# A change to a kernel

A Trainium2 kernel in raw Bass. Each change is traced through the code before it is run; then its result is given, and at the end why.

## The inputs

From the reference program:

~~~python
D_MODEL = 1024
BATCH = 1
SEQ = 256
DEPTH = 1
CHUNK = 64
EPS = 1e-6
LRU_WIDTH = D_MODEL
LRU_HEADS = 8
LRU_HEAD_DIM = LRU_WIDTH // LRU_HEADS
LRU_CONV = 4
LRU_C = 8.0
CONV_WIDTH = D_MODEL
CONV_GROUPS = 8
CONV_K = 3
N_BRANCHES = 2
IN_COLS = 2 * LRU_WIDTH + 3 * CONV_WIDTH + N_BRANCHES * D_MODEL
PEER_HEADS = 8
PEER_NKEYS = 128
PEER_N = PEER_NKEYS * PEER_NKEYS
PEER_DKEY = 256
PEER_HALF = PEER_DKEY // 2
PEER_TOPK = 16
PEER_BLOCK = 128
DEPTH_2 = 2
N_MIXERS = 4
ROPE_THETA = 500000.0
Q_BLOCK = 128
LN_EPS = 1e-5
RMS_EPS = 1e-6
MAX_POS_OFFSET = 4096
DIFF_HEADS = 8
DIFF_HEAD_DIM = 64
FOX_HEADS = 16
FOX_HEAD_DIM = 64
MLA_HEADS = 16
MLA_NOPE = 64
MLA_ROPE = 32
MLA_V = 64
MLA_Q_RANK = 384
MLA_KV_RANK = 256
MOBA_HEADS = 16
MOBA_HEAD_DIM = 64
MOBA_BLOCK = 256
MOBA_TOPK = 3
MOBA_Q_CHUNK = 32
PARTIAL_ROT = 64 // 4
D_FF = 2816
CONV_WIDTH_2 = 3
DEEPNORM_ALPHA = (2 * DEPTH_2) ** 0.25
DEEPNORM_BETA = (8 * DEPTH_2) ** -0.25
_drawn_inputs = setup_inputs
def setup_inputs(seed=0):
    out = dict(first_inputs(seed))
    for name, value in second_inputs(seed + 1).items():
        if name != "x":
            out[name + "_2"] = value
    return out
def setup_inputs(seed=0):
    import zlib
    import numpy as np
    out = dict(_drawn_inputs(seed))
    spreads = {}
    factors = {'b_a': 37.703,
     'b_x': 25.341,
     'diff_lambda_q2_2': 8.0,
     'diff_lambda_k2_2': 8.0,
     'diff_subln_g_2': 86.277,
     'ffn_conv_b_2': 8.0,
     'diff_lambda_q1_2': 64.0,
     'diff_lambda_k1_2': 8.0}
    for name, (base, spread) in spreads.items():
        noise = np.random.default_rng([zlib.crc32(name.encode()), seed]).standard_normal(out[name].shape)
        drawn = base * np.exp(spread * noise) if base else spread * noise
        out[name] = __import__('jax').numpy.asarray(drawn.astype(out[name].dtype))
    for name, factor in factors.items():
        out[name] = (out[name] * factor).astype(out[name].dtype)
    return out
~~~

## The kernel

This version passes the check below. Parts that the changes do not touch are left out, as marked.

~~~python
import math
from contextlib import ExitStack
import numpy as np
import concourse.bass as bass
from concourse import mybir
F32 = mybir.dt.float32
F32R = mybir.dt.float32r
I32 = mybir.dt.int32
U32 = mybir.dt.uint32
ALU = mybir.AluOpType
ACT = mybir.ActivationFunctionType
AX = mybir.AxisListType
SEQ, D = 256, 1024
PARTS = 128
TB = SEQ // PARTS
KC = D // PARTS
HALF = 512
EPS_RMS, EPS_LN = 1e-6, 1e-5
MIX_GROUPS = 7
HEADS, NKEYS, TOPK = 8, 128, 16
D_FF = 2816
FF_CHUNKS = D_FF // PARTS
ALPHA = 4 ** 0.25
LAMBDA_INIT = 0.8 - 0.6 * math.exp(0.0)
SCALE = 64 ** -0.5
MASKED = -1e30
GELU_C, GELU_A = math.sqrt(2.0 / math.pi), 0.044715
TWO_PI_PARTS = (6.28125, 0.0019350051879882812, 3.019916050561733e-07)
ROUND = 1.5 * 2.0 ** 23
G1, CA, CAB, BA, BX, LAM, CB, G2, SP4, NSP4, HBA, HBX = 0, 1, 5, 6, 7, 8, 9, 12, 13, 14, 15, 16
NP = 17
IDENT, PERM, IOTA, FREQ, HSEL = 0, 128, 256, 384, 385
NCONST = 401
EARLY_OF_ROUND = (3, 4, 4, 9)
EARLY = sum(EARLY_OF_ROUND)
LATE = NKEYS - EARLY
ARENA = 32768
class Chain:
    def __init__(self, eng, sem):
        self.eng, self.sem, self.base, self.n = eng, sem, 0, 0
        self.it, self.per = None, 0
    def enter(self, it, per, rounds_before=0):
        self.it, self.per = it, per
        self.start, self.first = self.base + self.n, rounds_before
        self.base, self.n = self.start, 0
    def leave(self, rounds):
        assert self.n == self.per, (self.n, self.per)
        self.base, self.n, self.it = self.start + rounds * self.per, 0, None
    def step(self, ins):
        ins.then_inc(self.sem, 1)
        self.n += 1
        return ins
    def wait(self):
        if self.it is None:
            self.eng.wait_ge(self.sem, self.base + self.n)
        else:
            self.eng.wait_ge(self.sem, (self.it - self.first) * self.per + (self.base + self.n))
    def link(self, ins):
        self.step(ins)
        self.wait()
STREAM = [("mix", 8 * KC), ("mix_out", KC), ("query", 16), ("expert", NKEYS + LATE),
          ("diff_v", KC), ("diff_qk", 16), ("diff_out", KC), ("ffn0", 3 * FF_CHUNKS),
          ("fox_f", 1), ("fox_v", KC), ("fox_qk", 16), ("fox_out", KC), ("ffn1", 3 * FF_CHUNKS)]
TOTAL = sum(n for _, n in STREAM)
RING = 4
def start_of(phase):
    count = 0
    for name, n in STREAM:
        if name == phase:
            return count
        count += n
    raise KeyError(phase)
class Piece:
    def __init__(self, phase, k, it=0, per=0):
        assert per % RING == 0 or isinstance(it, int)
        self.n = (start_of(phase) if phase else 0) + k
        self.it, self.per = it, per
        if isinstance(it, int):
            self.n, self.it, self.per = self.n + it * per, 0, 0
    @property
    def slot(self):
        return self.n % RING
    @property
    def before(self):
        return self.n // RING if isinstance(self.it, int) else self.it * (self.per // RING) + self.n // RING
    @property
    def count(self):
        return self.n // RING + 1 if isinstance(self.it, int) else self.it * (self.per // RING) + (self.n // RING + 1)
    @property
    def loads(self):
        return 16 * self.count if isinstance(self.it, int) else self.it * (16 * self.per // RING) + 16 * (self.n // RING + 1)
    def later(self, k):
        p = Piece(None, 0)
        p.n, p.it, p.per = self.n + k, self.it, self.per
        return p
def piece_u(j, it=0):
    return Piece("expert", j if j < 3 else 2 * j - 2, it, 8)
def piece_v(j, it=0):
    return Piece("expert", 2 * j + 3, it, 8) if j < LATE - 3 else Piece("expert", j + LATE, it, 4)
def piece_gate(l, n, it=0):
    return Piece(f"ffn{l}", 3 * n - 1 if n else 0, it, 12)
def piece_up(l, n, it=0):
    return Piece(f"ffn{l}", 3 * n if n else 1, it, 12)
def piece_out(l, n, it=0):
    return Piece(f"ffn{l}", 3 * n + 4 if n < FF_CHUNKS - 1 else 3 * n + 2, it, 12)
def build(nc, x, w_mix, w_gate, w_out, w_query, keys, u_tab, v_tab, diff_qk, diff_v, diff_out,
# ... lines 107 to 109 left out
    with ctx:
        def sb(name, shape, dt=F32):
            return ctx.enter_context(nc.sbuf_tensor(name, shape, dt))
        def sem(name):
            return ctx.enter_context(nc.semaphore(name))
# ... lines 115 to 128 left out
        ps = ctx.enter_context(nc.psum_tensor("ps", [PARTS, 8 * HALF], F32))
        def bank(b, lo=0, n=HALF):
            return ps[:, b * HALF + lo:b * HALF + lo + n]
        def cols(t, p, lo=0, n=D):
            return t[:, p.slot * D + lo:p.slot * D + lo + n]
        def part(lo, n):
            return arena[:, lo:lo + n]
        def at(t, start, n):
            return t[:, bass.ds(start, n)]
        def chunk_of(t, k):
            return t[:, k * SEQ:(k + 1) * SEQ]
        def weights_of(token, j, j_end):
            return arena[:, :].rearrange("p (j t) -> p j t", t=SEQ)[:, j:j_end, bass.ds(token, 4)].rearrange("p j t -> p t j")
        def coefficients(j, it):
            return coef[j % 2] if j < LATE else at(arena, it * (4 * SEQ) + j * SEQ, SEQ)
        def act_tokens(g):
            return (3,) if g % 2 == 0 else (2, 3)
        def scattered(g):
            return bank(g).rearrange("p (t j) -> p t j", t=4)
        def turned_part(t, n):
            return t[:, :].rearrange("p (c t) -> p c t", c=KC)[:, 4 * (n % 2):4 * (n % 2) + 4, n // 2 * PARTS:(n // 2 + 1) * PARTS]
# ... lines 150 to 171 left out
        M_OUT = 0
# ... lines 173 to 191 left out
        best = part(7744, 64)
        sel = part(7808, 3 * SEQ)
        expsum = part(8576, 32)
        early_u = [part(9216 + D * n, D) for n in range(4)]
# ... lines 196 to 230 left out
        turned_high, xc_high, merged_high, coef_high = (
            sem(n) for n in ("turned_high", "xc_high", "merged_high", "coef_high"))
        xc_low, merged_low, coef_low = (sem(n) for n in ("xc_low", "merged_low", "coef_low"))
        dve_steps, act_steps = sem("dve_steps"), sem("act_steps")
        pool_ready = sem("pool_ready")
# ... lines 236 to 244 left out
        q_ready, score_done, sc_ready, sc_used = (sem(n) for n in ("q_ready", "score_done", "sc_ready", "sc_used"))
        shifted_ready, exp_ready, sel_ready, sel_turned, chosen_ready = (
            sem(n) for n in ("shifted_ready", "exp_ready", "sel_ready", "sel_turned", "chosen_ready"))
        one_hots_ready, act_one_hots_ready = sem("one_hots_ready"), sem("act_one_hots_ready")
        distance_ready, scat_done, w_written = sem("distance_ready"), sem("scat_done"), sem("w_written")
        gelu_ready, coef_ready = sem("gelu_ready"), sem("coef_ready")
        xf_ready, early_done, early_gelu, early_weighed = (
            sem(n) for n in ("xf_ready", "early_done", "early_gelu", "early_weighed"))
        early_loaded = [sem(f"early_loaded{n}") for n in range(4)]
        angle_ready, rope_ready, lamdot_ready, lamexp_ready = (
# ... lines 255 to 264 left out
        def rounds(eng, n, body):
            body(0)
            with eng.Fori(1, n) as it:
                body(it)
        def opening(it):
            return isinstance(it, int) and it == 0
        def following(it, e):
            return (it, 1) if e == 0 else (it + 1, 0)
        GROUP_BANKS = (4, 0, 1, 4)
        def two_left(it):
            return not (isinstance(it, int) and it == HEADS // 2 - 1)
        def all_pairs(eng, body, n=4, chain=None, steps=0):
            body(0, 0)
            body(0, 1)
            with eng.Fori(1, n - 1) as it:
                if chain:
                    chain.enter(it, steps, 1)
                body(it, 0)
                body(it, 1)
            if chain:
                chain.leave(n - 2)
            body(n - 1, 0)
            body(n - 1, 1, last=True)
        def expert_steps(eng, step):
            step(0, 0)
            with eng.Fori(0, (LATE - 4) // 4) as it:
                for j in range(1, 5):
                    step(j, it)
            step(LATE - 3, 0)
            with eng.Fori(0, EARLY // 4) as it:
                for j in range(LATE - 2, LATE + 2):
                    step(j, it)
            for j in range(NKEYS - 2, NKEYS):
                step(j, 0)
        def ffn_steps(eng, step, chain=None, steps=0):
            step(0, 0)
            with eng.Fori(0, 4) as it:
                if chain:
                    chain.enter(it, 4 * steps)
                for n in range(1, 5):
                    step(n, it)
            if chain:
                chain.leave(4)
            for n in range(17, FF_CHUNKS):
                step(n, 0)
        @block.sync
        def _(sp):
            def load(p, src, n=D):
                if not (isinstance(p.before, int) and p.before == 0):
                    sp.wait_ge(slot_low[p.slot], p.before)
                sp.dma_start(cols(raw, p, 0, n), src).then_inc(slot_loaded[p.slot], 16)
            def pick(t, i):
                return t[i] if isinstance(i, int) else t[bass.ds(i, 1)].rearrange("o p n -> (o p) n")
            def mix_round(c):
                for g in range(MIX_GROUPS):
                    if opening(c) and g == 2:
                        sp.dma_start(params[:, :], params_in).then_inc(small_loaded, 16)
                        sp.dma_start(lambdas, lambdas_in.partition_broadcast(PARTS)).then_inc(small_loaded, 16)
                        sp.dma_start(subln[:, :], subln_in.partition_broadcast(PARTS)).then_inc(small_loaded, 16)
                    load(Piece("mix", g, c, 8), pick(w_mix[g], c))
                load(Piece("mix", 7, c, 8), pick(w_gate, c), 2 * PARTS)
            sp.dma_start(h_tok[:, D:2 * D], x[:, 1, :]).then_inc(x_loaded[1], 16)
            rounds(sp, KC, mix_round)
            sp.dma_start(ffn_params[:, :], ffn_params_in).then_inc(ffn_params_loaded, 16)
            sp.dma_start(keysT, keys).then_inc(keys_loaded, 16)
            for k in range(KC):
                load(Piece("mix_out", k), w_out[k])
            p = 0
            for it, early in enumerate(EARLY_OF_ROUND):
                for q in range(4 * it, 4 * it + 4):
                    load(Piece("query", q), w_query[q])
                if it == 3:
                    for j in range(3):
                        load(piece_u(j), u_tab[j])
                if it == 0:
                    sp.wait_ge(merged_ready, KC)
                for p in range(p, p + early):
                    if p >= 4:
                        sp.wait_ge(early_done, p - 3)
                    sp.dma_start(early_u[p % 4], u_tab[LATE + p]).then_inc(early_loaded[p % 4], 16)
                p += 1
                if it == 0:
                    sp.wait_ge(h_ready, TB)
                    sp.dma_start(h_saved, h_tok[:, :]).then_inc(h_kept, 16)
            def expert_step(j, it):
                if j == NKEYS - 2:
                    sp.wait_ge(coef_low, LATE)
                    sp.wait_ge(h_kept, 16)
                    sp.dma_start(h_back, h_saved).then_inc(h_back_loaded, 16)
                    sp.dma_start(rope[:, 0:SEQ].bitcast(I32), positions_in.partition_broadcast(PARTS)).then_inc(pos_loaded, 16)
                    sp.dma_start(mask, mask_in).then_inc(mask_loaded, 16)
                load(piece_v(j, it), pick(v_tab, it * 4 + j))
                if j < LATE - 3:
                    load(piece_u(j + 3, it), pick(u_tab, it * 4 + (j + 3)))
                if opening(it) and j == 0:
                    sp.wait_ge(one_hots_ready, SEQ // 4)
                    sp.wait_ge(act_one_hots_ready, SEQ // 4)
            expert_steps(sp, expert_step)
            def attention_weights(kind, v_src, qk_src, out_src):
                if kind == "fox":
                    load(Piece("fox_f", 0), fox_f)
                for k in range(KC):
                    load(Piece(f"{kind}_v", k), v_src[k])
                with sp.Fori(0, 4) as it:
                    for n in range(4):
                        load(Piece(f"{kind}_qk", n, it, 4), pick(qk_src, it * 4 + n))
                for k in range(KC):
                    load(Piece(f"{kind}_out", k), out_src[k])
            def ffn_weights(l):
                def step(n, it):
                    if n < FF_CHUNKS - 1:
                        load(piece_gate(l, n + 1, it), pick(ffn_in[l], it * 8 + (2 * n + 2)))
                        load(piece_up(l, n + 1, it), pick(ffn_in[l], it * 8 + (2 * n + 3)))
                    load(piece_out(l, n, it), pick(ffn_out[l], it * 4 + n))
                load(piece_gate(l, 0), ffn_in[l][0])
                load(piece_up(l, 0), ffn_in[l][1])
                ffn_steps(sp, step)
            attention_weights("diff", diff_v, diff_qk, diff_out)
            ffn_weights(0)
            attention_weights("fox", fox_v, fox_qk, fox_out)
            ffn_weights(1)
            for b in range(TB):
                sp.wait_ge(normed, 6 * TB + b + 1)
                sp.dma_start(out[:, b, :], h_tok[:, b * D:(b + 1) * D]).then_inc(stored, 16)
            sp.wait_ge(stored, 16 * TB)
        @block.gpsimd
        def _(pool):
            pool.memset(stats[:, :], -0.5).then_inc(pool_ready, 1)
            def inverse_roots(first, last):
                for n in range(TB * first, TB * last):
                    b = slice(n % TB, n % TB + 1)
                    pool.wait_ge(var_ready, n + 1)
                    pool.tensor_tensor(rstd[:, b], var[:, b], halfpow[:, b], ALU.pow).then_inc(rstd_ready, 1)
            pool.wait_ge(pool_ready, 1)
            inverse_roots(0, 3)
            pool.memset(ones256, 1.0).then_inc(pool_ready, 1)
            s = att_sems[0]
            with pool.Fori(0, HEADS) as it:
                pool.wait_ge(s["ovar_ready"], it + 1)
                pool.tensor_tensor(orstd, ovar, halfpow2, ALU.pow).then_inc(s["orstd_ready"], 1)
            inverse_roots(3, 4)
            pool.memset(bias_rows, 0.0).then_inc(pool_ready, 1)
            inverse_roots(4, 7)
        @block.scalar
        def _(a):
            chain = Chain(a, act_steps)
            a.dma_start(h_tok[:, 0:D], x[:, 0, :]).then_inc(x_loaded[0], 16)
            a.dma_start(consts[:, :], consts_in).then_inc(consts_loaded, 16)
            def load_rows(first, n):
                for r in range(n):
                    a.dma_start(rows[:, r * D:(r + 1) * D], rows_in[first + r:first + r + 1, :].partition_broadcast(PARTS)
                                ).then_inc(rows_loaded, 16)
            def sum_squares(k, centred):
                for b in range(TB):
                    if k >= 1:
                        a.wait_ge(h_ready, TB * (k - 1) + b + 1)
                    else:
                        a.wait_ge(x_loaded[b], 16)
                    bias = negmean[:, b:b + 1] if centred else 0.0
                    squares_of_h = tmp if k < 2 else part(15360, TB * D)
                    a.activation(squares_of_h[:, b * D:(b + 1) * D], h_tok[:, b * D:(b + 1) * D], ACT.Square,
                                 bias=bias, accum_out=sumsq[:, b:b + 1]).then_inc(sumsq_ready, 1)
            def take_high(p, n=D):
                a.wait_ge(slot_loaded[p.slot], p.loads)
                if not (isinstance(p.before, int) and p.before == 0):
                    a.wait_ge(slot_done[p.slot], p.before)
                a.activation(cols(high, p, 0, n), cols(raw, p, 0, n), ACT.Copy).then_inc(slot_high[p.slot], 1)
            def ahead(p, n=D):
                if p.n + RING < TOTAL:
                    take_high(p.later(RING), n)
            def evacuate_turned(k, gain=None):
                for n in range(4):
                    a.wait_ge(turned, 4 * k + n + 1)
                    if gain is None:
                        ins = a.activation(turned_part(xh, n), bank(n).rearrange("p (c t) -> p c t", c=4), ACT.Copy)
                    else:
                        for i in range(4):
                            c = 4 * (n % 2) + i
                            ins = a.activation(turned_part(xh, n)[:, i], bank(n, i * PARTS, PARTS), ACT.Copy,
                                               scale=params[:, c * NP + gain:c * NP + gain + 1])
                    ins.then_inc(turned_high, 1)
# ... lines 446 to 453 left out
            a.wait_ge(lam_neg, 1)
            a.activation(part(mx + 4200, KC), part(mx + 4200, KC), ACT.Exp, scale=-1.0).then_inc(lam_exp, 1)
            a.wait_ge(lamdot_ready, 1)
            a.activation(lam2, lam2, ACT.Exp).then_inc(lamexp_ready, 1)
            def take_root(n):
                a.wait_ge(m_ready, n)
                a.activation(root, msq, ACT.Sqrt, scale=0.25).then_inc(root_ready, 1)
            def merged_high_part(c):
                a.wait_ge(merged_ready, c + 1)
                a.activation(chunk_of(xh, c), part(M_OUT + c * SEQ, SEQ), ACT.Copy).then_inc(merged_high, 1)
            def mix_round(c, last=False):
                later = not opening(c)
                piece = [Piece("mix", g, c, 8) for g in range(8)]
                for g in range(3):
                    ahead(piece[g])
                if later:
                    take_root(c)
                    a.wait_ge(cv_done, c)
                a.activation(vb_sb, bank(1, 0, SEQ), ACT.Copy).then_inc(vb_ready, 1)
                a.wait_ge(xc_ready, c + 1)
                if later:
                    a.wait_ge(slot_done[3], piece[7].later(-8).count)
                a.activation(chunk_of(yh, 0), xc, ACT.Copy).then_inc(xc_high, 1)
                ahead(piece[3], 2 * PARTS)
                ahead(piece[4])
                if later:
                    a.wait_ge(ga_used, c)
                a.activation(sq, bank(3, 0, SEQ), ACT.Square).then_inc(sq_ready, 1)
                ahead(piece[5])
                a.wait_ge(inner_ready, c + 1)
                a.activation(tg, inner, ACT.Tanh, scale=GELU_C).then_inc(tg_ready, 1)
                ahead(piece[6])
                if later:
                    a.wait_ge(tm_used, c)
                a.activation(tm, bank(4), ACT.Tanh, scale=0.5).then_inc(tm_ready, 1)
                if last:
                    for k in range(KC - 1):
                        merged_high_part(k)
                ahead(piece[7])
                a.wait_ge(pst_ready, c + 1)
                if later:
                    a.wait_ge(merged_ready, c)
                a.activation(tr, bank(5, 0, SEQ), ACT.Tanh, scale=0.5, bias=pst[:, HBA:HBA + 1])
                a.activation(ti, bank(5, SEQ, SEQ), ACT.Tanh, scale=0.5, bias=pst[:, HBX:HBX + 1]).then_inc(ri_ready, 1)
                a.wait_ge(ri_ready, c + 1)
                a.activation(tt, tr, ACT.Tanh, scale=pst[:, SP4:SP4 + 1], bias=pst[:, SP4:SP4 + 1]).then_inc(tt_ready, 1)
                a.activation(decay, tr, ACT.Exp, scale=pst[:, NSP4:NSP4 + 1],
                             bias=pst[:, NSP4:NSP4 + 1]).then_inc(decay_ready, 1)
            mix_round(0)
            with a.Fori(1, KC - 1) as it:
                mix_round(it)
            mix_round(KC - 1, last=True)
            take_root(KC)
            merged_high_part(KC - 1)
            for c in range(KC):
                ahead(Piece("mix_out", c))
            sum_squares(1, False)
            evacuate_turned(1, G2)
            early = 0
            for it in range(4):
                for q in range(4):
                    p = Piece("query", 4 * it + q)
                    a.wait_ge(slot_done[p.slot], p.count)
                    if it >= 1:
                        a.wait_ge(score_done, it)
                    a.activation(qs[:, q * SEQ:(q + 1) * SEQ], bank(4 + q, 0, SEQ), ACT.Copy).then_inc(q_ready, 1)
                    if 4 * it + q < 15:
                        ahead(p)
                a.wait_ge(score_done, it + 1)
                if it >= 2:
                    a.wait_ge(sc_used, it - 1)
                for b in range(TB):
                    ins = a.activation(sc[it % 2][:, b * HALF:(b + 1) * HALF], bank(2 * (it % 2) + b), ACT.Copy)
                ins.then_inc(sc_ready, 1)
                for early in range(early, early + EARLY_OF_ROUND[it]):
                    a.wait_ge(early_done, early + 1)
                    a.activation(part((LATE + early) * SEQ, SEQ), bank(4 + early % 4, 0, SEQ), ACT.Gelu_apprx_tanh
                                 ).then_inc(early_gelu, 1)
                early += 1
            a.wait_ge(shifted_ready, 1)
            a.activation(sel[:, 0:SEQ], sel[:, 0:SEQ], ACT.Exp).then_inc(exp_ready, 1)
            v0, u0 = piece_v(0), piece_u(0)
            take_high(v0)
            ahead(u0)
            for b in range(2):
                a.wait_ge(sel_turned, b + 1)
                n = (2 - b) * SEQ
                a.activation(chosen[:, b * HALF:b * HALF + n], bank(b, 0, n), ACT.Copy).then_inc(chosen_ready, 1)
            a.activation(minus_weight, bank(0, 0, SEQ), ACT.Copy, scale=-1.0).then_inc(chosen_ready, 1)
            a.wait_ge(chosen_ready, 3)
            def distances(token, g):
                for u in act_tokens(g):
                    ins = a.activation(distance[2 * (g % 2) + u - 2], iota, ACT.Abs, scale=-1.0,
                                       bias=at(chosen, token + (2 * SEQ + u), 1))
                ins.then_inc(distance_ready, 1)
            def act_one_hots(token, g, n):
                a.wait_ge(distance_ready, n)
                for u in act_tokens(g):
                    ins = a.activation(one_hot_w[g % 2][:, u * PARTS:(u + 1) * PARTS], distance[2 * (g % 2) + u - 2], ACT.Relu,
                                       scale=at(minus_weight, token + u, 1), bias=at(chosen, token + u, 1))
                ins.then_inc(act_one_hots_ready, 1)
            def scatter_round(it, last=False):
                for g in range(4):
                    if not (last and g >= 2):
                        distances(it * 16 + (4 * g + 8), g)
                    a.wait_ge(scat_done, it * 4 + (g + 1))
                    a.activation(weights_of(it * 16 + 4 * g, 0, LATE), scattered(g)[:, :, 0:LATE], ACT.Copy).then_inc(w_written, 1)
                    if not (last and g >= 2):
                        act_one_hots(it * 16 + (4 * g + 8), g, it * 4 + (g + 3))
            a.wait_ge(h_kept, 16)
            for g in range(2):
                distances(4 * g, g)
                act_one_hots(4 * g, g, g + 1)
            with a.Fori(0, SEQ // 16 - 1) as it:
                scatter_round(it)
            scatter_round(SEQ // 16 - 1, last=True)
            def gelu_block(j, it=0, first=False):
                p = piece_u(j, it)
                a.wait_ge(slot_done[p.slot], p.count)
                if not first:
                    a.wait_ge(coef_low, it * 4 + (j - 1))
                a.activation(coef[j % 2], bank(4 + j % 4, 0, SEQ), ACT.Gelu_apprx_tanh).then_inc(gelu_ready, 1)
            def coef_high_part(j, it=0, first=False):
                if j < LATE:
                    a.wait_ge(coef_ready, it * 4 + (j + 1))
                if not first:
                    p = piece_v(j - 2, it)
                    a.wait_ge(slot_done[p.slot], p.count)
                a.activation(chunk_of(yh, j % 2), coefficients(j, it), ACT.Copy).then_inc(coef_high, 1)
            def expert_step(j, it):
                if j + 2 < LATE:
                    gelu_block(j + 2, it)
                if j < LATE - 2:
                    ahead(piece_v(j, it))
                if j + 2 < NKEYS:
                    coef_high_part(j + 2, it)
                if j >= LATE - 2:
                    ahead(piece_v(j, it))
                if j + 3 < LATE:
                    ahead(piece_u(j + 3, it))
            a.wait_ge(scat_done, SEQ // 4)
            gelu_block(0, first=True)
            gelu_block(1, first=True)
            coef_high_part(0, first=True)
            coef_high_part(1, first=True)
            for j in (1, 2):
                ahead(piece_u(j))
            expert_steps(a, expert_step)
            load_rows(0, 1)
            a.dma_start(fbias[0:16, :], forget_bias_in).then_inc(bias_loaded, 16)
            sum_squares(2, False)
            evacuate_turned(2)
            load_rows(1, 2)
            a.wait_ge(angle_ready, 1)
            a.activation(rope, angles, ACT.Sin).then_inc(rope_ready, 1)
            def turned_group_high(k, g):
                a.wait_ge(turned, 4 * k + g + 1)
                a.activation(xh[:, g * HALF:(g + 1) * HALF], bank(GROUP_BANKS[g]), ACT.Copy).then_inc(turned_high, 1)
            def attention(kind, s, k_turn):
                if kind == "fox":
                    ahead(Piece("fox_f", 0))
                    a.wait_ge(fz_ready, 1)
                    a.activation(fz_e, fz_e, ACT.Exp, scale=-1.0).then_inc(fexp_ready, 1)
                for k in range(KC):
                    ahead(Piece(f"{kind}_v", k))
# ... lines 619 to 621 left out
                def qk_out(it, e):
                    k_piece = Piece(f"{kind}_qk", 2 * e + 1, it, 4)
                    a.wait_ge(slot_done[k_piece.slot], k_piece.count)
                    if not opening(it):
                        a.wait_ge(s["rope_done" if kind == "diff" else "scores_done"], it * 2 + (e - 1))
                    a.activation(qk[e], bank(4), ACT.Copy).then_inc(s["qk_ready"], 1)
                def exponentials(it, e):
                    a.wait_ge(s["max_ready"], it * 2 + (e + 1))
                    for m in range(4):
                        ins = a.activation(pr[:, m * SEQ:(m + 1) * SEQ], sm[:, m * SEQ:(m + 1) * SEQ], ACT.Exp,
                                           scale=SCALE, bias=nb4[:, m:m + 1], accum_out=l4[:, m:m + 1])
                    ins.then_inc(s["probs_ready"], 1)
# ... lines 634 to 677 left out
                def hidden(n, it=0, first=False):
                    ahead(piece_gate(l, n, it))
                    a.wait_ge(s["conv_ready"], it * 4 + (n + 1))
                    a.activation(act[n % 2], conv[n % 2], ACT.Silu).then_inc(s["silu_ready"], 1)
                    ahead(piece_up(l, n, it))
                    a.wait_ge(s["hid_ready"], it * 4 + (n + 1))
                    if not first:
                        p = piece_out(l, n - 2, it)
                        a.wait_ge(slot_done[p.slot], p.count)
                    a.activation(chunk_of(yh, n % 2), hid[n % 2], ACT.Copy).then_inc(s["hid_high"], 1)
                def step(n, it):
                    if n + 1 < FF_CHUNKS:
                        hidden(n + 1, it, first=(opening(it) and n == 0))
                    ahead(piece_out(l, n, it))
# ... lines 692 to 701 left out
            attention("fox", att_sems[1], 6)
            sum_squares(5, True)
            evacuate_turned(7)
            load_rows(7, 2)
            ffn(1)
            sum_squares(6, True)
        @block.tensor
        def _(pe):
            def turn(k, src, norm=None):
                for n in range(4):
                    t = n // 2
                    if norm is not None:
                        pe.wait_ge(normed, TB * norm + t + 1)
                    for i in range(4):
                        c = 4 * (n % 2) + i
                        ins = pe.transpose(bank(n, i * PARTS, PARTS), src[:, t * D + c * PARTS:t * D + (c + 1) * PARTS], ident)
                    ins.then_inc(turned, 1)
            def products(dst, left, right, start, stop):
                pe.matmul(dst, left[1], right[0], start=start, stop=False)
                pe.matmul(dst, left[0], right[1], start=False, stop=False)
                return pe.matmul(dst, left[0], right[0], start=False, stop=stop)
            def project_in(p, dst):
                pe.wait_ge(slot_low[p.slot], p.count)
                for k in range(KC):
                    ins = products(dst, (cols(high, p, k * PARTS, PARTS), cols(low, p, k * PARTS, PARTS)),
                                   (chunk_of(xh, k), chunk_of(xl, k)), k == 0, k == KC - 1)
                ins.then_inc(slot_done[p.slot], 1)
            def project_out(p, src_high, src_low, k, first, last, norm_next=False):
                pe.wait_ge(slot_low[p.slot], p.count)
                for t in range(TB):
                    xs = slice(k * SEQ + t * PARTS, k * SEQ + (t + 1) * PARTS)
                    for half in range(2):
                        pe.matmul(bank(2 * t + half), src_low[:, xs], cols(high, p, half * HALF, HALF), start=first, stop=False)
                    for half in range(2):
                        pe.matmul(bank(2 * t + half), src_high[:, xs], cols(low, p, half * HALF, HALF), start=False, stop=False)
                    for half in range(2):
                        ins = pe.matmul(bank(2 * t + half), src_high[:, xs], cols(high, p, half * HALF, HALF), start=False, stop=last)
                    if norm_next and last and t == 0:
                        ins.then_inc(first_tile_done, 1)
                ins.then_inc(slot_done[p.slot], 1)
            pe.wait_ge(consts_loaded, 16)
            turn(0, tmp, 0)
            pe.wait_ge(xT_ready, 4)
            def mix_round(c):
                later = not isinstance(c, int)
                dsts = [(bank(0, 0, SEQ), xc_ready), (bank(1, 0, SEQ), cv_done), (bank(1, SEQ, SEQ), None),
                        (bank(2, 0, SEQ), bb_used), (bank(3, 0, SEQ), ga_used), (bank(4, 0, SEQ), tm_ready),
                        (bank(4, SEQ, SEQ), None)]
                for g, (dst, free) in enumerate(dsts):
                    if later and free is not None:
                        pe.wait_ge(free, c)
                    project_in(Piece("mix", g, c, 8), dst)
                gate = Piece("mix", 7, c, 8)
                pe.wait_ge(xc_low, c + 1)
                pe.wait_ge(slot_low[gate.slot], gate.count)
                if later:
                    pe.wait_ge(ri_ready, c)
                for n in range(2):
                    ins = products(bank(5, n * SEQ, SEQ), (cols(high, gate, n * PARTS, PARTS), cols(low, gate, n * PARTS, PARTS)),
                                   (chunk_of(yh, 0), chunk_of(yl, 0)), True, True)
                ins.then_inc(slot_done[gate.slot], 1)
            rounds(pe, KC, mix_round)
            for k in range(KC):
                pe.wait_ge(merged_low, k + 1)
                project_out(Piece("mix_out", k), xh, xl, k, k == 0, k == KC - 1, norm_next=True)
            turn(1, tmp, 1)
            pe.wait_ge(xT_ready, 8)
            pe.wait_ge(keys_loaded, 16)
            early = 0
            for it in range(4):
                for q in range(4):
                    if it >= 1:
                        pe.wait_ge(early_gelu, early)
                    project_in(Piece("query", 4 * it + q), bank(4 + q, 0, SEQ))
                if it >= 2:
                    pe.wait_ge(sc_ready, it - 1)
                for q in range(4):
                    pe.wait_ge(q_ready, 4 * it + q + 1)
                    for t in range(TB):
                        ins = pe.matmul(bank(2 * (it % 2) + t, q * PARTS, PARTS),
                                        qs[:, q * SEQ + t * PARTS:q * SEQ + (t + 1) * PARTS],
                                        keysT[:, (4 * it + q) * PARTS:(4 * it + q + 1) * PARTS], start=True, stop=True)
                ins.then_inc(score_done, 1)
                if it == 0:
                    pe.wait_ge(xf_ready, 1)
                for early in range(early, early + EARLY_OF_ROUND[it]):
                    pe.wait_ge(early_loaded[early % 4], 16 * (early // 4 + 1))
                    if early >= 4:
                        pe.wait_ge(early_gelu, early - 3)
                    for k in range(KC):
                        ins = pe.matmul(bank(4 + early % 4, 0, SEQ), early_u[early % 4][:, k * PARTS:(k + 1) * PARTS],
                                        chunk_of(xf, k), start=(k == 0), stop=(k == KC - 1))
                    ins.then_inc(early_done, 1)
                early += 1
            for j in range(3):
                if j == 0:
                    pe.wait_ge(early_gelu, EARLY)
                project_in(piece_u(j), bank(4 + j, 0, SEQ))
            pe.wait_ge(sel_ready, 1)
            for n in range(3):
                for t in range(TB):
                    ins = pe.transpose(bank(n // 2, (n % 2) * SEQ + t * PARTS, PARTS),
                                       sel[:, n * SEQ + t * PARTS:n * SEQ + (t + 1) * PARTS], ident)
                if n != 0:
                    ins.then_inc(sel_turned, 1)
            def scatter_round(it):
                for g in range(4):
                    pe.wait_ge(one_hots_ready, it * 4 + (g + 1))
                    pe.wait_ge(act_one_hots_ready, it * 4 + (g + 1))
                    if not opening(it):
                        pe.wait_ge(early_weighed, it * 4 + (g - 3))
                    for u in range(4):
                        ins = pe.matmul(bank(g, u * PARTS, PARTS), one_hot[g % 2][:, u * PARTS:(u + 1) * PARTS],
                                        one_hot_w[g % 2][:, u * PARTS:(u + 1) * PARTS], start=True, stop=True)
                    ins.then_inc(scat_done, 1)
            rounds(pe, SEQ // 16, scatter_round)
            def expert_step(j, it):
                pe.wait_ge(coef_low, it * 4 + (j + 1))
                project_out(piece_v(j, it), chunk_of(yh, j % 2), chunk_of(yl, j % 2), 0,
                            first=(opening(it) and j == 0), last=(j == NKEYS - 1), norm_next=True)
                if j + 3 < LATE:
                    if not (opening(it) and j == 0):
                        pe.wait_ge(gelu_ready, it * 4 + j)
                    project_in(piece_u(j + 3, it), bank(4 + (j + 3) % 4, 0, SEQ))
            pe.wait_ge(early_weighed, SEQ // 4)
            expert_steps(pe, expert_step)
            turn(2, h_tok, 2)
            def attention(kind, s, k_turn):
                pe.wait_ge(xT_ready, 4 * k_turn)
                if kind == "fox":
                    project_in(Piece("fox_f", 0), bank(7, 0, SEQ))
                for k in range(KC):
                    project_out(Piece(f"{kind}_v", k), xh, xl, k, k == 0, k == KC - 1)
                def project(it, e, n):
                    project_in(Piece(f"{kind}_qk", 2 * e + n, it, 4), bank(4, n * SEQ, SEQ))
                def rotate(it, e):
                    pe.wait_ge(s["qk_ready"], it * 2 + (e + 1))
                    pe.matmul(bank(5), perm, qk[e], start=True, stop=True).then_inc(s["rotated"], 1)
                def scores(it, e):
                    src = (qkr if kind == "diff" else qk)[e]
                    pe.wait_ge(s["rope_done" if kind == "diff" else "qk_ready"], it * 2 + (e + 1))
                    if not opening(it):
                        pe.wait_ge(s["max_ready"], it * 2 + (e - 1))
                    elif e == 0:
                        pe.wait_ge(s["v_ready"], 1)
                        if kind == "fox":
                            pe.wait_ge(bias_ready, 1)
                    for t in range(TB):
                        if kind == "fox":
                            for m in range(2):
                                pe.matmul(bank(2 * e + m, t * SEQ, SEQ), ones,
                                          at(bias_rows, it * 4 * SEQ + (2 * e + m) * SEQ, SEQ), start=True, stop=False)
                        for m in range(2):
                            ins = pe.matmul(bank(2 * e + m, t * SEQ, SEQ), src[64 * m:64 * m + 64, t * PARTS:(t + 1) * PARTS],
                                            src[64 * m:64 * m + 64, SEQ:2 * SEQ], start=(kind == "diff"), stop=True)
                    ins.then_inc(s["scores_done"], 1)
                def turn_group(g):
                    pe.wait_ge(s["o_ready"], 2 * g + 2)
                    for i in range(2):
                        for t in range(TB):
                            lo = t * D + (2 * g + i) * PARTS
                            ins = pe.transpose(bank(GROUP_BANKS[g], i * SEQ + t * PARTS, PARTS), o_tok[:, lo:lo + PARTS], ident)
                    ins.then_inc(turned, 1)
                def output(k):
                    project_out(Piece(f"{kind}_out", k), xh, xl, k, k == 0, k == KC - 1, norm_next=True)
                def pair(it, e, last=False):
                    n1 = it * 2 + (e + 1)
                    if not last and kind == "diff":
                        rotate(*following(it, e))
                    if two_left(it):
                        pe.wait_ge(s["qk_ready"], it * 2 + (e + 2))
                        project(it + 1, e, 0)
                    if not last:
                        scores(*following(it, e))
                    if kind == "diff":
                        pe.wait_ge(s["mixed_ready"], n1)
                        for n, (t, k) in enumerate(((0, 0), (1, 0), (1, 1))):
                            ins = pe.transpose(bank(6, n * PARTS, PARTS), att[:, t * SEQ + k * PARTS:t * SEQ + (k + 1) * PARTS], ident)
# ... lines 880 to 931 left out
            def ffn(l, k_turn):
# ... lines 933 to 935 left out
                def gate_and_up(n, it=0):
                    project_in(piece_gate(l, n, it), bank(4 + 2 * (n % 2), 0, SEQ))
                    project_in(piece_up(l, n, it), bank(5 + 2 * (n % 2), 0, SEQ))
                def step(n, it):
                    if n + 1 < FF_CHUNKS:
                        if not (opening(it) and n == 0):
                            pe.wait_ge(s["hid_ready"], it * 4 + n)
                        gate_and_up(n + 1, it)
                    pe.wait_ge(s["hid_low"], it * 4 + (n + 1))
                    project_out(piece_out(l, n, it), chunk_of(yh, n % 2), chunk_of(yl, n % 2), 0,
                                first=(opening(it) and n == 0), last=(n == FF_CHUNKS - 1), norm_next=True)
# ... lines 947 to 954 left out
        def _(v):
            chain = Chain(v, dve_steps)
            link = chain.link
            def take_low(p, n=D):
                v.wait_ge(slot_high[p.slot], p.count)
                v.tensor_tensor(cols(low, p, 0, n), cols(raw, p, 0, n), cols(high, p, 0, n).bitcast(F32), ALU.subtract
                                ).then_inc(slot_low[p.slot], 1)
            def ahead(p, n=D):
                if p.n + RING < TOTAL:
                    take_low(p.later(RING), n)
            def low_of(dst, src, src_high):
                return v.tensor_tensor(dst, src, src_high.bitcast(F32), ALU.subtract)
# ... lines 967 to 978 left out
            def log1p_of_exp(dst, e, t):
                z, z2 = t
                link(v.tensor_scalar(z, e, 2.0, None, ALU.add))
                link(v.reciprocal(z, z))
                link(v.tensor_tensor(z, z, e, ALU.mult))
                link(v.tensor_tensor(z2, z, z, ALU.mult))
                link(v.tensor_scalar(dst, z2, 1.0 / 15.0, None, ALU.mult))
                for n in (13, 11, 9, 7, 5, 3):
                    link(v.scalar_tensor_tensor(out=dst, in0=dst, scalar=1.0 / n, in1=z2, op0=ALU.add, op1=ALU.mult))
                link(v.scalar_tensor_tensor(out=dst, in0=dst, scalar=1.0, in1=z, op0=ALU.add, op1=ALU.mult))
                link(v.tensor_scalar(dst, dst, 2.0, None, ALU.mult))
            def variance(k, b, eps):
                v.wait_ge(sumsq_ready, TB * k + b + 1)
                v.tensor_scalar(var[:, b:b + 1], sumsq[:, b:b + 1], 1.0 / D, eps, ALU.mult, ALU.add).then_inc(var_ready, 1)
            def tile(t, b):
                return t[:, b * D:(b + 1) * D]
            def rms(k):
                for b in range(TB):
                    variance(k, b, EPS_RMS)
                for b in range(TB):
                    v.wait_ge(rstd_ready, TB * k + b + 1)
                    v.tensor_scalar(tile(tmp, b), tile(h_tok, b), rstd[:, b:b + 1], None, ALU.mult).then_inc(normed, 1)
            def wait_for_tile(k, b, last):
                if b == 0:
                    v.wait_ge(first_tile_done, k)
                else:
                    v.wait_ge(slot_done[last.slot], last.count)
# ... lines 1006 to 1057 left out
            def finish(c, n):
                v.wait_ge(root_ready, n)
                v.wait_ge(decay_ready, n)
                link(v.tensor_tensor(ix, ix, root, ALU.mult))
                link(v.tensor_tensor_scan(msq, decay, ix, 0.0, ALU.mult, ALU.add))
                link(v.tensor_tensor(gate_a, gate_a, msq, ALU.mult))
                v.scalar_tensor_tensor(out=at(arena, c, SEQ), in0=gate_a, scalar=0.5, in1=gate_b,
                                       op0=ALU.mult, op1=ALU.add).then_inc(merged_ready, 1)
            def merged_low_part(c):
                v.wait_ge(merged_high, c + 1)
                low_of(chunk_of(xl, c), part(M_OUT + c * SEQ, SEQ), chunk_of(xh, c)).then_inc(merged_low, 1)
# ... lines 1069 to 1151 left out
            for it in range(4):
# ... lines 1153 to 1156 left out
                def scores(b, q):
                    return sc[it % 2][:, b * HALF + q * PARTS:b * HALF + (q + 1) * PARTS]
                def places(t, b, q, n):
                    return t[:, (b * 4 + q) * 16 + 8 * n:(b * 4 + q) * 16 + 8 * n + 8]
# ... lines 1161 to 1182 left out
                def cd(t, m):
                    return t[:, m * 256:(m + 1) * 256]
                def bp(t, m, n):
                    return t[:, m * 16 + 8 * n:m * 16 + 8 * n + 8]
# ... lines 1187 to 1200 left out
                heads = slice(32 * it, 32 * it + 32)
                sel3 = sel.rearrange("p (n b k) -> p n b k", n=3, b=TB)
                def chosen_of(n):
                    return sel3[:, n, :, heads].rearrange("p b (h k) -> p b h k", h=2)
# ... lines 1205 to 1207 left out
                if it == 3:
                    ins.then_inc(shifted_ready, 1)
                for n, (by, op) in enumerate(((4, ALU.logical_shift_right), (15, ALU.bitwise_and))):
                    link(v.tensor_single_scalar(digit, posu, by, op))
# ... lines 1212 to 1220 left out
                    chain.step(ins)
            v.wait_ge(exp_ready, 1)
            w3 = sel[:, 0:SEQ].rearrange("p (g k) -> p g k", k=16)
            s16 = expsum[:, 0:16]
            link(v.tensor_reduce(s16, w3, AX.X, ALU.add))
# ... lines 1226 to 1228 left out
            take_low(piece_v(0))
            ahead(piece_u(0))
            v.wait_ge(chosen_ready, 2)
            v.wait_ge(h_kept, 16)
            weight, sel_i, sel_j = (chosen[:, n * SEQ:(n + 1) * SEQ] for n in range(3))
            iota4 = iota.unsqueeze(1).to_broadcast([PARTS, 4, PARTS])
            def weigh_early(n, token, g):
                v.wait_ge(w_written, n)
                w = weights_of(token, LATE, NKEYS)
                v.tensor_tensor(w, w, scattered(g)[:, :, LATE:], ALU.mult).then_inc(early_weighed, 1)
            def one_hot_round(it):
                for g in range(4):
# ... lines 1241 to 1255 left out
            def weigh(j, it=0):
                v.wait_ge(gelu_ready, it * 4 + (j + 1))
                v.tensor_tensor(coef[j % 2], coef[j % 2], at(arena, it * 4 * SEQ + j * SEQ, SEQ), ALU.mult).then_inc(coef_ready, 1)
            def coef_low_part(j, it=0):
                v.wait_ge(coef_high, it * 4 + (j + 1))
                low_of(chunk_of(yl, j % 2), coefficients(j, it), chunk_of(yh, j % 2)).then_inc(coef_low, 1)
            def expert_step(j, it):
                if j + 2 < LATE:
                    weigh(j + 2, it)
                if j < LATE - 2:
                    ahead(piece_v(j, it))
                if j + 2 < NKEYS:
                    coef_low_part(j + 2, it)
                if LATE - 2 <= j < NKEYS - 1:
                    ahead(piece_v(j, it))
                if j + 3 < LATE:
                    ahead(piece_u(j + 3, it))
            weigh(0)
            weigh(1)
            coef_low_part(0)
            coef_low_part(1)
            for j in (1, 2):
                ahead(piece_u(j))
            expert_steps(v, expert_step)
            last = piece_v(NKEYS - 1)
# ... lines 1281 to 1339 left out
                def turned_group_low(g):
                    v.wait_ge(turned_high, 4 * k_turn + g + 1)
                    cs = slice(g * HALF, (g + 1) * HALF)
                    low_of(xl[:, cs], bank(GROUP_BANKS[g]), xh[:, cs]).then_inc(xT_ready, 1)
                def rotary(it, e):
                    v.wait_ge(s["rotated"], it * 2 + (e + 1))
                    if not opening(it):
                        v.wait_ge(s["scores_done"], it * 2 + (e - 1))
                    three = lambda t: t.rearrange("p (n t) -> p n t", n=2)
                    v.tensor_tensor(three(rot), three(bank(5)), rope2[1], ALU.mult)
                    link(v.tensor_tensor(three(qkr[e]), three(qk[e]), rope2[0], ALU.mult))
                    v.tensor_tensor(qkr[e], qkr[e], rot, ALU.add).then_inc(s["rope_done"], 1)
# ... lines 1352 to 1368 left out
                def maxima(it, e):
                    v.wait_ge(s["scores_done"], it * 2 + (e + 1))
                    for m in range(2):
                        ins = v.tensor_tensor(sm[:, m * HALF:(m + 1) * HALF], bank(2 * e + m), mask, ALU.add)
                    link(ins)
                    link(v.tensor_reduce(mx4, sm.rearrange("p (m k) -> p m k", m=4), AX.X, ALU.max))
                    v.tensor_scalar(nb4, mx4, -SCALE, None, ALU.mult).then_inc(s["max_ready"], 1)
# ... lines 1376 to 1450 left out
                def step(n, it):
                    if n + 1 < FF_CHUNKS:
                        hidden(n + 1, it)
                        ahead(piece_out(l, n, it))
# ... lines 1455 to 1471 left out
def _in_pieces(w):
    n = w.shape[1] // PARTS
    return w.reshape(KC, PARTS, n, PARTS).transpose(2, 1, 0, 3).reshape(n, PARTS, D)
def _by_feature(v):
    v = v.reshape(-1, v.shape[-1] // PARTS, PARTS)
    return v.transpose(2, 1, 0)
# ... lines 1478 to 1492 left out
def _causal_mask():
    q, k = np.arange(PARTS)[:, None], np.arange(SEQ)[None]
    return np.concatenate([np.where(k <= q + b * PARTS, 0.0, MASKED) for b in range(TB)], 1).astype(np.float32)
def kernel(**inputs):
# ... lines 1497 to 1510 left out
    def qk_pieces(w):
        p = _in_pieces(w[:, :2 * D])
        return p.reshape(2, 8, PARTS, D).transpose(1, 0, 2, 3).reshape(16, PARTS, D)
# ... lines 1514 to 1547 left out
    args = [nc.dram_tensor(k, v.shape, mybir.dt.from_np(v.dtype), kind="ExternalInput").ap() for k, v in arrays.items()]
    out = nc.dram_tensor("out", (PARTS, TB, D), F32, kind="ExternalOutput").ap()
    h_saved = nc.dram_tensor("h_saved", (PARTS, TB * D), F32, kind="Internal").ap()
# ... lines 1551 to 1555 left out
~~~

## The check

Each version is built for the chip and then run in the instruction-level simulator with its race detector on. The run must end, and the outputs must be finite and agree with the reference within bounds. A version can fail by a data race, a semaphore race, a deadlock, NaN or inf, wrong values, a read of memory that it has not written, or a refusal by the build. The simulator fills memory that was never written with NaN and refuses most reads of bytes that still belong to an earlier tile.

## Change 1, to the kernel above

~~~diff
--- before.py
+++ after.py
@@ -31,7 +31,7 @@
 NP = 17
 IDENT, PERM, IOTA, FREQ, HSEL = 0, 128, 256, 384, 385
 NCONST = 401
-EARLY_OF_ROUND = (3, 4, 4, 9)
+EARLY_OF_ROUND = (3, 4, 5, 8)
 EARLY = sum(EARLY_OF_ROUND)
 LATE = NKEYS - EARLY
 ARENA = 32768
~~~

### Trace

1. The diff has one hunk: `EARLY_OF_ROUND` goes from (3, 4, 4, 9) to (3, 4, 5, 8). It moves one early block from query round 3 to round 2. It reaches the SP loads into `early_u[p % 4]`, the PE early products in banks 4 to 7, the ACT Gelu loop, and the semaphores `early_done`, `early_gelu` and `early_loaded`. No shape or name changes.

2. Derived constants. EARLY = 3+4+5+8 = 20, as before, so LATE = 108. `TOTAL`, the expert schedule and `expert_steps` trip counts ((108-4)/4 = 26 and 20/4 = 5) are unchanged. The arena columns `(LATE + early) * SEQ` run over the same 20 blocks.

3. Index ranges by round. SP's `p`, PE's `early` and ACT's `early` each advance past the last index of a round, giving 0–2, 3–6, 7–11, 12–19. Formerly they were 0–2, 3–6, 7–10, 11–19. All three loops take the same constant, so they agree on block numbers.

4. Does bank reuse within round 2 hold with five blocks? Banks are 7, 4, 5, 6, 7 for blocks 7 to 11. Block 11 reuses bank 7 after block 7. PE has `pe.wait_ge(early_gelu, early - 3)`, which is 8 for block 11, meaning that block 7's Gelu has completed. The next round's query products wait `early_gelu, early` with `early` = 12. Bank ordering closes on those two waits.

5. Does the `early_u` buffer reuse hold? Block 11 uses buffer 3, last held by block 7. SP executes `if p >= 4: sp.wait_ge(early_done, p - 3)`, which is `early_done >= 8` for p = 11: the PE must have finished block 7. The overwrite is ordered. PE waits `early_loaded[3] >= 16 * (11 // 4 + 1)` = 48, the third load into that buffer (blocks 3, 7, 11), which matches.

6. That SP wait is new in round 2. Formerly the round's last block was p = 10, needing `early_done >= 7`, and blocks 0 to 6 all belong to rounds 0 and 1. Now p = 11 needs 8, so it needs block 7, which is in round 2 itself. SP's queue executes the wait in place, so what lies behind it matters: the loop next enters `it` = 3 and issues `load(Piece("query", q), w_query[q])` for q = 12 to 15. Can round 2 reach block 7 on PE without query 12 being loaded?

7. PE in round 2: `project_in` of queries 8 to 11, then for each q `pe.wait_ge(q_ready, 4 * it + q + 1)`, so 9, 10, 11, 12, then `score_done`, then the early loop starting at block 7. Block 7 therefore needs `q_ready >= 12`.

8. ACT in round 2, q = 0: it waits for `slot_done` of query 8 and `score_done >= 2`, copies into `qs`, and increments `q_ready` to 9. Next, in the same iteration, `if 4 * it + q < 15: ahead(p)` holds for 8. `ahead` calls `take_high(p.later(RING))`, which is query 12.
 `take_high` first executes `a.wait_ge(slot_loaded[p.slot], p.loads)`. The query phase starts at 64 + 8 = 72, so query 12 is piece 84: slot 0, loads = 16 * (84 // 4 + 1) = 352. Query 8 is piece 80, whose load leaves slot 0 at 336. Only the load of query 12 supplies the remaining 16.

9. Could something else issue that load or skip the wait? `slot_loaded` is incremented in the printed code only by SP's `load`, and query 12 is loaded only in SP round 3, after p = 11. The ACT wait comes before the copy for query 9, so `q_ready` stays at 9.

10. The cycle: SP waits for `early_done >= 8` with the value at 7 (blocks 0 to 6). PE waits for `q_ready >= 10` before it can run block 7. ACT waits for slot 0 at 352, which SP issues only after its wait. No timing escapes it, since each engine's stream is in order. The DVE lines left out of the query loop cannot supply any of these: they do not produce `early_done`, which is PE's matmul increment, nor SP's load.

11. Round 3 for comparison: SP loads queries 12 to 15 and `u_tab` pieces 0 to 2 before its early blocks. ACT's `ahead` there reaches only those pieces, with query 15 excluded by `< 15`. Same-round waits on `early_done` are harmless there, which is why only the last round could hold more than four blocks without this cycle.

12. Weighing: bank and buffer reuse are ordered, and the arena indices are unchanged. The three-engine cycle in round 2 is met on every schedule, before any output is written. The forecast is a hang among SP, ACT and PE.

Verdict before the run: it deadlocks (chance of passing: 2 in 100).

### Result

The version deadlocked.

~~~text
DeadlockException: Deadlock detected!
simulate(): machine quiescent with 32 timeline(s) still parked — deadlock:
  Core 0: ACT waits for SP, SP waits for PE, PE waits for ACT.
  The program has branches, so an instruction said to be still to come may never run.
  Core 0: ACT is stuck at I-1210 (EventSemaphore, just before kernel.py:431): slot_loaded0 (Sem100) is 336 and must be >= 352. SP I-193 (DMACopy, kernel.py:315) woul
~~~

## Trying a fix

Step 10 found this fault: `slot_loaded0` at 336 lacks query 12's load, step 8's 352. The message is cut during SP's part. SP must issue queries 12 to 15 before block 11's load waits for `early_done`; carrying that block into SP's round 3 does so.

~~~diff
--- before.py
+++ after.py
@@ -332,4 +332,5 @@
             p = 0
             for it, early in enumerate(EARLY_OF_ROUND):
+                early = min(early, 4) if it < 3 else EARLY - p
                 for q in range(4 * it, 4 * it + 4):
                     load(Piece("query", q), w_query[q])
~~~

SP now issues 3, 4, 4 and 9 early loads, still 20, while PE and ACT keep 3, 4, 5 and 8. Queries 12 to 15 and three `u_tab` pieces precede block 11; their slots need only earlier queries. Block 7 then releases buffer 3. The remaining risk is that ACT writes arena columns 30464 to 30719 a round sooner, where left-out tiles might lie; the range is one block, so success is likely. Chance of passing: 88 in 100.

The patched version passed the check.

The pass confirms that the patch cures the cycle; it was not run on a chip. PE and ACT keep block 11 in round 2. Only SP's load of it moves back to round 3, so its prefetch ahead of queries 12 to 15 is given up. The `slot_low` counts that the loads of queries 12 to 15 and of the three `u_tab` pieces wait for come from DVE lines left out here; the pass shows that they arrive.

"SP must issue queries 12 to 15" asks too much: ACT takes query 15 after its copy of query 11 raises `q_ready` to 12, so 12 to 14 suffice.

## Why change 1 failed

The deciding rule comes from the code: before the last round, a round of more than four early blocks makes SP wait on that round's own first block ahead of the next queries' loads. In the original every round before the last held at most four, so every reuse wait there was met by an earlier round. A chip would most likely hang too (not run), since the Trainium skill's page on DMA bandwidth and descriptors puts a DMA's semaphore wait on the issuing sequencer before dispatch.

The trace in hindsight. The forecast of a hang was right, and steps 6 to 10 decided it. Step 11 also holds: queries 12 to 14 reach ahead to pieces 88 to 90, which SP loads before round 3's early blocks. The claim in step 10 that left-out DVE lines supply neither semaphore rested on unseen lines; the message bears it out by naming just ACT, SP and PE in the cycle. Step 4 and step 5 checked reuse in PE and SP separately, and both orders hold in the patched version, which keeps block 11 in PE's round 2.

To carry over. When a change moves prefetches between rounds of an engine's in-order instruction stream, take each buffer-reuse wait and check whether the work that satisfies it needs a load queued behind that wait. Include loads that another engine takes one ring turn ahead.
